# SSM table preparation: the per-group kernel-matrix product is reformulated as column-tiled matmuls with a later transpose, with matching changes to semaphore counts and Pool ordering

A Trainium2 kernel in raw Bass, reviewed for correctness before it was run.

## The reference

~~~python
import math
import jax, jax.numpy as jnp
from jax import lax
import numpy as np
D_MODEL = 1024
BATCH = 1
SEQ = 256
DEPTH = 2
D_MIX = D_MODEL
SSM_WIDTH = D_MIX // 2
SSM_CH = 16
SSM_GROUPS = SSM_WIDTH // SSM_CH
SSM_STATE = 64
GM_WIDTH = D_MIX - SSM_WIDTH
GM_HEADS = 4
GM_HEAD_DIM = GM_WIDTH // GM_HEADS
GM_CHUNK = 128
D_FF = ((8 * D_MODEL // 3 + 127) // 128) * 128
IN_COLS = SSM_WIDTH + 2 * GM_WIDTH
EPS = 1e-6
DT_MIN = 1e-3
DT_MAX = 1e-1
kernel_name = "hybrid_s5_gmlp_macaron"
def rmsnorm(x, g):
    xf = x.astype(jnp.float32)
    y = xf * lax.rsqrt(jnp.mean(xf * xf, axis=-1, keepdims=True) + EPS)
    return (y * g.astype(jnp.float32)).astype(x.dtype)
def swiglu(h, w_in, w_out):
    gu = h @ w_in
    g, u = gu[..., :D_FF], gu[..., D_FF:]
    return (jax.nn.silu(g) * u) @ w_out
def s5_group(u, a_re, a_im, log_dt, b_re, b_im, c_re, c_im, d_skip, glu_w, glu_b):
    bsz, seq = u.shape[0], u.shape[1]
    f32 = jnp.float32
    ug = u.reshape(bsz, seq, SSM_GROUPS, SSM_CH).astype(f32)
    lam = lax.complex(a_re.astype(f32), a_im.astype(f32))
    dt = jnp.exp(log_dt.astype(f32))[:, None]
    lam_bar = jnp.exp(lam * dt)
    b_mat = lax.complex(b_re.astype(f32), b_im.astype(f32))
    b_bar = ((lam_bar - 1.0) / lam)[..., None] * b_mat
    bu = jnp.einsum('blgc,gpc->blgp', ug, b_bar)
    a_elems = jnp.broadcast_to(lam_bar, (seq, SSM_GROUPS, SSM_STATE))
    def combine(left, right):
        a_l, b_l = left
        a_r, b_r = right
        return a_r * a_l, a_r * b_l + b_r
    def scan_one(bu_b):
        _, h = lax.associative_scan(combine, (a_elems, bu_b), axis=0)
        return h
    h = jax.vmap(scan_one)(bu)
    c_mat = lax.complex(c_re.astype(f32), c_im.astype(f32))
    y = jnp.einsum('blgp,gcp->blgc', h, c_mat).real + d_skip.astype(f32) * ug
    y = jax.nn.gelu(y)
    z = jnp.einsum('blgc,gce->blge', y, glu_w.astype(f32)) + glu_b.astype(f32)
    out = z[..., :SSM_CH] * jax.nn.sigmoid(z[..., SSM_CH:])
    return out.reshape(bsz, seq, SSM_WIDTH).astype(u.dtype)
def gmlp_group(u, v, v_gain, w_s, b_s):
    bsz, seq = u.shape[0], u.shape[1]
    u = jax.nn.gelu(u)
    v = jax.nn.gelu(v).reshape(bsz, seq // GM_CHUNK, GM_CHUNK, GM_HEADS, GM_HEAD_DIM)
    v = rmsnorm(v, v_gain.reshape(GM_HEADS, GM_HEAD_DIM))
    mask = jnp.tril(jnp.ones((GM_CHUNK, GM_CHUNK), dtype=bool))
    ws = jnp.where(mask[None], w_s, jnp.zeros_like(w_s))
    s = jnp.einsum('hts,bnshd->bnthd', ws, v) + b_s.T[None, None, :, :, None]
    return u * s.reshape(bsz, seq, GM_WIDTH)
def setup_inputs(seed: int = 0) -> dict:
    key = jax.random.key(seed)
    ks = jax.random.split(key, 26)
    f32 = jnp.float32
    nrm = lambda k, shape, scale: scale * jax.random.normal(k, shape, f32)
    gain = lambda k, shape: 1.0 + 0.05 * jax.random.normal(k, shape, f32)
    n_idx = jnp.arange(SSM_STATE, dtype=f32)
    return {
        "x": jax.random.normal(ks[0], (BATCH, SEQ, D_MODEL), f32),
        "norm_ffn1": gain(ks[1], (DEPTH, D_MODEL)),
        "ffn1_w_in": nrm(ks[2], (DEPTH, D_MODEL, 2 * D_FF), D_MODEL ** -0.5),
        "ffn1_w_out": nrm(ks[3], (DEPTH, D_FF, D_MODEL), D_FF ** -0.5),
        "norm_mix": gain(ks[4], (DEPTH, D_MODEL)),
        "mix_w_in": nrm(ks[5], (DEPTH, D_MODEL, IN_COLS), D_MODEL ** -0.5),
        "ssm_a_re": -0.5 + nrm(ks[6], (DEPTH, SSM_GROUPS, SSM_STATE), 0.01),
        "ssm_a_im": math.pi * n_idx + nrm(ks[7], (DEPTH, SSM_GROUPS, SSM_STATE), 0.01),
        "ssm_log_dt": jax.random.uniform(ks[8], (DEPTH, SSM_GROUPS), f32,
                                         math.log(DT_MIN), math.log(DT_MAX)),
        "ssm_b_re": nrm(ks[9], (DEPTH, SSM_GROUPS, SSM_STATE, SSM_CH), (2 * SSM_CH) ** -0.5),
        "ssm_b_im": nrm(ks[10], (DEPTH, SSM_GROUPS, SSM_STATE, SSM_CH), (2 * SSM_CH) ** -0.5),
        "ssm_c_re": nrm(ks[11], (DEPTH, SSM_GROUPS, SSM_CH, SSM_STATE), (2 * SSM_STATE) ** -0.5),
        "ssm_c_im": nrm(ks[12], (DEPTH, SSM_GROUPS, SSM_CH, SSM_STATE), (2 * SSM_STATE) ** -0.5),
        "ssm_d": nrm(ks[13], (DEPTH, SSM_GROUPS, SSM_CH), 1.0),
        "ssm_glu_w": nrm(ks[14], (DEPTH, SSM_GROUPS, SSM_CH, 2 * SSM_CH), SSM_CH ** -0.5),
        "ssm_glu_b": nrm(ks[15], (DEPTH, SSM_GROUPS, 2 * SSM_CH), 0.02),
        "gm_v_gain": gain(ks[16], (DEPTH, GM_WIDTH)),
        "gm_w_s": nrm(ks[17], (DEPTH, GM_HEADS, GM_CHUNK, GM_CHUNK), 0.5 * GM_CHUNK ** -0.5),
        "gm_b_s": 1.0 + nrm(ks[18], (DEPTH, GM_HEADS, GM_CHUNK), 0.1),
        "gain_ssm_out": gain(ks[19], (DEPTH, SSM_WIDTH)),
        "gain_gm_out": gain(ks[20], (DEPTH, GM_WIDTH)),
        "mix_w_out": nrm(ks[21], (DEPTH, D_MIX, D_MODEL), D_MIX ** -0.5),
        "norm_ffn2": gain(ks[22], (DEPTH, D_MODEL)),
        "ffn2_w_in": nrm(ks[23], (DEPTH, D_MODEL, 2 * D_FF), D_MODEL ** -0.5),
        "ffn2_w_out": nrm(ks[24], (DEPTH, D_FF, D_MODEL), D_FF ** -0.5),
        "norm_final": gain(ks[25], (D_MODEL,)),
    }
def reference(x, norm_ffn1, ffn1_w_in, ffn1_w_out, norm_mix, mix_w_in,
              ssm_a_re, ssm_a_im, ssm_log_dt, ssm_b_re, ssm_b_im, ssm_c_re, ssm_c_im,
              ssm_d, ssm_glu_w, ssm_glu_b, gm_v_gain, gm_w_s, gm_b_s,
              gain_ssm_out, gain_gm_out, mix_w_out, norm_ffn2, ffn2_w_in, ffn2_w_out,
              norm_final):
    for l in range(DEPTH):
        x = x + 0.5 * swiglu(rmsnorm(x, norm_ffn1[l]), ffn1_w_in[l], ffn1_w_out[l])
        z = rmsnorm(x, norm_mix[l]) @ mix_w_in[l]
        u_ssm = z[..., :SSM_WIDTH]
        u_gm = z[..., SSM_WIDTH:SSM_WIDTH + GM_WIDTH]
        v_gm = z[..., SSM_WIDTH + GM_WIDTH:]
        y_ssm = s5_group(u_ssm, ssm_a_re[l], ssm_a_im[l], ssm_log_dt[l],
                         ssm_b_re[l], ssm_b_im[l], ssm_c_re[l], ssm_c_im[l],
                         ssm_d[l], ssm_glu_w[l], ssm_glu_b[l])
        y_gm = gmlp_group(u_gm, v_gm, gm_v_gain[l], gm_w_s[l], gm_b_s[l])
        y = jnp.concatenate([rmsnorm(y_ssm, gain_ssm_out[l]),
                             rmsnorm(y_gm, gain_gm_out[l])], axis=-1)
        x = x + y @ mix_w_out[l]
        x = x + 0.5 * swiglu(rmsnorm(x, norm_ffn2[l]), ffn2_w_in[l], ffn2_w_out[l])
    return rmsnorm(x, norm_final)
_drawn_inputs = setup_inputs
def setup_inputs(seed=0):
    import zlib
    import numpy as np
    out = dict(_drawn_inputs(seed))
    spreads = {}
    factors = {'ssm_a_re': 200.0,
     'ssm_glu_b': 2.83,
     'gm_v_gain': 5.142,
     'norm_ffn2': 2.919,
     'ssm_a_im': 26.688,
     'ssm_log_dt': 26.976,
     'ssm_b_re': 35.792,
     'ssm_b_im': 36.144,
     'ssm_c_re': 36.472,
     'ssm_c_im': 36.96}
    for name, (base, spread) in spreads.items():
        noise = np.random.default_rng([zlib.crc32(name.encode()), seed]).standard_normal(out[name].shape)
        drawn = base * np.exp(spread * noise) if base else spread * noise
        out[name] = __import__('jax').numpy.asarray(drawn.astype(out[name].dtype))
    for name, factor in factors.items():
        out[name] = (out[name] * factor).astype(out[name].dtype)
    return out
~~~

## The kernel before

This version passed the check below.

Parts that the change does not touch are left out, as marked.

~~~python
import math
from contextlib import ExitStack
import numpy as np
import concourse.bass as bass
from concourse import mybir
F32 = mybir.dt.float32
F32R = mybir.dt.float32r
I32 = mybir.dt.int32
ALU = mybir.AluOpType
ACT = mybir.ActivationFunctionType
AXX = mybir.AxisListType.X
DEPTH, L, D, P = 2, 256, 1024, 128
FF = 2816
KT = D // P
FT = FF // P
UB = FF // 256
G, CH, ST = 32, 16, 64
NQ = G // 2
T = 4
NC = L // T
HEADS = 4
EPS = 1e-6
RAW, RING = 3, 4
UP1, DN1 = 0, 4 * UB
IN, OUT = DN1 + FT, DN1 + FT + 12
UP2 = OUT + KT
DN2 = UP2 + 4 * UB
HALVES = DN2 + FT
UPS, DNS = (UP1, UP2), (DN1, DN2)
GAIN_OUT = 3 * KT * DEPTH
GAINS = GAIN_OUT + 2 * 4 * DEPTH
PREP = 7
LOADS, LATE = 8, 3
PREP_SMALL = (0, 0)
GROUP_AT = ((9, 14, 16, 18), (11, 14, 16, 18))
SLOT_GM, SLOT_SSM = (4, 5, 6, 7), (0, 1, 4, 5)
ACC_FFN1, ACC_GM, ACC_SSM, ACC_FFN2 = range(4)
def half(l, h):
    return l * HALVES + h
def residuals(l, a):
    return 4 * (4 * l + a)
def sums(l, a):
    return 3 * (4 * l + a)
def norm_no(l, i):
    return 3 * l + i
def banks_of_stages():
    roles, out = (0, 1, 2, 3), {}
    for l in range(DEPTH):
        for stage in ("ffn1", "mix", "ffn2"):
            out[l, stage] = roles
            c0, c1, t0, t1 = roles
            roles = (c1, c0, t0, t1) if stage == "mix" else (t1, c1, c0, t0)
    out[DEPTH, "end"] = roles
    return out
ROLES = banks_of_stages()
def build(nc, a, out):
    stack = ExitStack()
    with stack:
        def sb(name, shape, dt=F32):
            return stack.enter_context(nc.sbuf_tensor(name, shape, dt))
        def sem(name):
            return stack.enter_context(nc.semaphore(name))
        with ExitStack() as first_use:
            h_hi = first_use.enter_context(nc.sbuf_tensor("h_hi", [P, FT, L], F32R))
            h_lo = first_use.enter_context(nc.sbuf_tensor("h_lo", [P, FT, L], F32R))
        u_blk = sb("u_blk", [P, NQ, 2, 32])
        t1 = sb("t1", [P, NQ, NC])
        t2 = sb("t2", [P, NQ, NC])
        t3 = sb("t3", [P, NQ, NC])
        ug = sb("ug", [P, 2, 512])
        vg = sb("vg", [P, 2, 512])
        vn = sb("vn", [P, 2, 512])
        rest = sb("rest", [P, 2 * FT * L - 7 * 1024])
        with ExitStack() as first_use:
            bp = first_use.enter_context(nc.sbuf_tensor("bp", [P, 4, 2, 4, T, CH], F32))
            b_raw = first_use.enter_context(nc.sbuf_tensor("b_raw", [P, 2, NQ, CH], F32))
        h_re = sb("h_re", [P, NQ, NC + 1])
        h_im = sb("h_im", [P, NQ, NC + 1])
        pad = sb("pad", [P, (10240 - 8 * NQ * (NC + 1)) // 4])
        raw = sb("raw", [P, RAW, 2048])
        w_hi = sb("w_hi", [P, RING, 1024], F32R)
# ... lines 82 to 87 left out
        junk = [sil[:, t].rearrange("p h m -> p (h m)") for t in range(2)]
        cw = sb("cw", [P, 2, NQ, T + 1, 2, CH])
        eb = sb("eb", [P, NQ, 2, P])
        gfin = eb[:, 0:4].rearrange("p q r m -> p (q r m)")
        kt_w = sb("kt_w", [P, NQ, T, 32])
        cosn = sb("cosn", [P, NQ, NC])
        sinn = sb("sinn", [P, NQ, NC])
        decay = sb("decay", [P, NQ, NC])
        gw = sb("gw", [P, HEADS, 2, P])
        ws_raw = sb("ws_raw", [P, HEADS, P])
        ws_p = cosn[:].rearrange("p q n -> p (q n)")[:, 0:HEADS * P].rearrange("p (i s) -> p i s", i=HEADS)
        ws_t = ws_raw
        vgain = sb("vgain", [P, 512])
        ident = sb("ident", [P, P])
        neg_half = sb("neg_half", [P, 1])
        neg_one = sb("neg_one", [P, 1])
        gain_rows = ws_p[0:GAINS, 0, :]
        gains = sb("gains", [P, GAINS])
        ssq = sb("ssq", [P, 4])
        ms_c = sb("ms_c", [P, 2])
        rstd_c = sb("rstd_c", [P, 2])
        w1 = sb("w1", [P, 2, 4, T, 2, CH])
        m_sb = sb("m_sb", [P, NQ, 32])
        cd = bp[:, 0:2].rearrange("p a r b s c -> p (a r b s c)").rearrange(
            "p (e r q c) -> p e r q c", e=2, r=2, c=CH)
        pt1 = sb("pt1", [P, NQ * 32])
        pt2 = sb("pt2", [P, NQ * 32])
        spk = decay[0:16].rearrange("p q n -> p (q n)")[:, 0:4 * P].rearrange("p (i m) -> p i m", i=4)
        c_raw = pt1[:].rearrange("p (i q m) -> p i q m", i=2, q=2)
        sraw = sb("sraw", [16, 34])
        gb_raw = sb("gb_raw", [2 * HEADS, P])
        bs_raw = sb("bs_raw", [HEADS, P])
        bs_p = sb("bs_p", [HEADS, P])
        sv = sb("sv", [P, 76])
        sc = sb("sc", [P, 36, NQ])
        ki = sb("ki", [P, 2 * NQ], I32)
        vss = sb("vss", [P, 8])
        vms = sb("vms", [P, 8])
        vrs = sb("vrs", [P, 8])
        oss = sb("oss", [P, 2])
        oms = sb("oms", [P, 4])
        ors = sb("ors", [P, 4])
        bank = [stack.enter_context(nc.psum_tensor(f"bank{i}", [P, 512], F32)) for i in range(8)]
# ... lines 131 to 143 left out
        pool_chain = sem("pool_chain")
        small_done, w1_done, prep_mm, prep_ev = sem("small_done"), sem("w1_done"), sem("prep_mm"), sem("prep_ev")
        msb_done, ktw_done, tables_done, gw_full = sem("msb_done"), sem("ktw_done"), sem("tables_done"), sem("gw_full")
        ku_done = sem("ku_done")
# ... lines 148 to 293 left out
        def _(pe):
# ... lines 295 to 328 left out
            def up_block(l, j, b):
                f = 2 * l + j
                pair = ROLES[l, stage_of(2 * j)][b % 2]
                if b > 1:
                    pe.wait_ge(hid_done, 2 * UB * f + 2 * (b - 2) + 2)
                for hh in range(4):
                    wide_half(l, 2 * j, UPS[j] + 4 * b + hh, hh, b == 0, pair)
                    if hh == 1 and b:
                        hidden_turn(l, j, b - 1)
                    if hh == 1 and f < DEPTH and b == PREP_SMALL[f] + 1:
                        prep_small(f, bank[2 * ROLES[l, stage_of(2 * j)][3]])
            def hidden_turn(l, j, b):
                f = 2 * l + j
                t0 = ROLES[l, stage_of(2 * j)][2]
                pe.wait_ge(hid_done, 2 * UB * f + 2 * b + 2)
                if b > 1:
                    pe.wait_ge(hlo_done, UB * f + b - 1)
                for ft in range(2):
                    for h in range(2):
                        c = ft * L + h * P
                        ins = nc.tensor.transpose(bank[2 * t0 + b % 2][:, c:c + P],
                                                  hid[:, b % 2, h, ft * P:ft * P + P], ident[:, :])
                ins.then_inc(hT_done, 1)
            def rows_part(s, a_hi, a_lo, pairs, first, last, parts):
                for c, h in parts:
                    tok = slice(h * P, h * P + P)
                    w = slice(c * 512, c * 512 + 512)
                    ins = three(bank[2 * pairs[c] + h][:, :], a_hi[:, tok], a_lo[:, tok],
                                w_hi[:, s, w], w_lo[:, s, w], first, last)
                return ins
            def rows_half(s, a_hi, a_lo, pairs, first, last):
                return rows_part(s, a_hi, a_lo, pairs, first, last, ((0, 0), (0, 1), (1, 0), (1, 1)))
            def last_rows(l, h, a_of, pairs, c, t, final):
                tok, w = slice(t * P, t * P + P), slice(c * 512, c * 512 + 512)
                for q in range(2):
                    s = half(l, h + q) % RING
                    a_hi, a_lo = a_of(q)
                    ins = three(bank[2 * pairs[c] + t][:, :], a_hi[:, tok], a_lo[:, tok],
                                w_hi[:, s, w], w_lo[:, s, w], False, q == 1)
                    if c and t:
                        ins.then_inc(half_done, 1)
                    elif q:
                        ins.then_inc(acc_done, 1)
            def stage_end(l, h, a_of, pairs, nxt):
                for q in range(2):
                    pe.wait_ge(lo_done, half(l, h + q) + 1)
                last_rows(l, h, a_of, pairs, 0, 0, nxt is None)
                if nxt is None:
                    last_rows(l, h, a_of, pairs, 1, 0, True)
                    last_rows(l, h, a_of, pairs, 0, 1, True)
                    last_rows(l, h, a_of, pairs, 1, 1, True)
                    return
                last_rows(l, h, a_of, pairs, 0, 1, False)
                x_turn(*nxt, 0, 0)
                last_rows(l, h, a_of, pairs, 1, 0, False)
                x_turn(*nxt, 0, 1)
                last_rows(l, h, a_of, pairs, 1, 1, False)
                x_turn(*nxt, 1, 0)
            def prep_small(p, o):
                pe.wait_ge(small_done, p * 2 + 1)
                for i in range(4):
                    nc.tensor.transpose(o[:, 16 * i:16 * i + 16], spk[:, i, :], ident[0:16, 0:16])
                nc.tensor.transpose(o[:, 64:72], gb_raw[:, :], ident[0:8, 0:8])
                nc.tensor.transpose(o[:, 72:76], bs_p[:, :], ident[0:4, 0:4]).then_inc(prep_mm, 1)
            def prep_c(p, o):
                pe.wait_ge(c_full, p * 128 + 128)
                for i in range(2):
                    for q8 in range(2):
                        ins = nc.tensor.transpose(o[:, (2 * i + q8) * P:(2 * i + q8 + 1) * P],
                                                  c_raw[:, i, q8, :], ident[:, :])
                ins.then_inc(prep_mm, 1)
            def prep_ws(p, o):
                pe.wait_ge(prep_ev, p * PREP + 1)
                pe.wait_ge(small_done, p * 2 + 2)
                for i in range(HEADS):
                    ins = nc.tensor.transpose(o[:, i * P:(i + 1) * P], ws_p[:, i, :], ident[:, :])
                ins.then_inc(prep_mm, 1)
            def prep_group(p, n, o_w, o_m):
                pe.wait_ge(prep_ev, p * PREP + 3 + n)
                pe.wait_ge(w1_done, p * 4 + n + 1)
                for k in range(2):
                    for q in range(4):
                        nc.tensor.transpose(o_w[k][:, q * P:(q + 1) * P],
                                            w1[:, k, q].rearrange("p s g c -> p (s g c)"), ident[:, :])
                for q in range(4):
                    for r in range(2):
                        ins = mm(o_m[:, q * 32:(q + 1) * 32],
                                 w1[:, r, q].rearrange("p s g c -> p (s g c)"),
                                 cw[:, r, n * 4 + q, 0, :, :].rearrange("p g c -> p (g c)"),
                                 start=r == 0, stop=r == 1)
                ins.then_inc(prep_mm, 1)
            def ffn(l, j):
                f = 2 * l + j
                c0, c1, t0, t1_ = ROLES[l, stage_of(2 * j)]
                for b in range(UB):
                    up_block(l, j, b)
                    if f < DEPTH:
                        if f == b == 0:
                            pe.wait_ge(gain_full, 16 * 4)
                            nc.tensor.transpose(bank[2 * t1_ + 1][:, 0:GAINS], gain_rows,
                                                ident[0:GAINS, 0:GAINS]).then_inc(gain_t, 1)
                        if f == 0 and b == 1:
                            pe.wait_ge(gain_done, 2)
                        if b == PREP_SMALL[f] + 1:
                            prep_c(f, bank[2 * t1_ + 1])
                        if b == 8:
                            prep_ws(f, bank[2 * t1_])
                pairs = (t1_, c1)
                if f < DEPTH:
                    pe.wait_ge(prep_ev, f * PREP + 3)
                pe.wait_ge(hid_done, 2 * UB * f + 2 * (UB - 2) + 2)
                for k in range(FT - 2):
                    h = DNS[j] + k
                    pe.wait_ge(hlo_done, UB * f + k // 2 + 1)
                    pe.wait_ge(lo_done, half(l, h) + 1)
                    rows_half(half(l, h) % RING, h_hi[:, k, :], h_lo[:, k, :], pairs, k == 0, False).then_inc(half_done, 1)
                    if k == 1:
                        hidden_turn(l, j, UB - 1)
                    if f < DEPTH and k in GROUP_AT[f]:
                        n = GROUP_AT[f].index(k)
                        if n == 0:
                            pe.wait_ge(hlo_done, UB * f + UB)
                        prep_group(f, n, (bank[2 * c0], bank[2 * c0 + 1]), bank[2 * t0])
                if f < DEPTH:
                    pe.wait_ge(prep_ev, f * PREP + PREP)
                pe.wait_ge(hlo_done, UB * f + UB)
                nxt = (l, 1) if j == 0 else (l + 1, 0) if l + 1 < DEPTH else None
                stage_end(l, DNS[j] + FT - 2, lambda q: (h_hi[:, FT - 2 + q, :], h_lo[:, FT - 2 + q, :]), pairs, nxt)
            def in_block(l, b, part):
                c0, c1, t0, t1_ = ROLES[l, "mix"]
                for hh in part:
                    wide_half(l, 1, IN + 4 * b + hh, hh, b == 0, (c0, c1, c0)[b])
            def mix(l):
                c0, c1, t0, t1_ = ROLES[l, "mix"]
                e = [[bank[2 * t + hf] for hf in range(2)] for t in (t0, t1_)]
                in_block(l, 0, range(4))
                in_block(l, 1, range(1))
                pe.wait_ge(u_done, l * 2 + 2)
                pe.wait_ge(prep_ev, l * PREP + PREP)
                for hf in range(2):
                    for r in range(2):
                        for q8 in range(8):
                            q = 8 * hf + q8
                            ins = mm(e[r][hf][:, q8 * NC:(q8 + 1) * NC], eb[:, q, r, :],
                                     u_blk[:, q].rearrange("p h n -> p (h n)"), start=True, stop=True)
                    ins.then_inc(e_done, 1)
                in_block(l, 1, range(1, 4))
                pe.wait_ge(zs_done, l * 2 + 2)
                in_block(l, 2, range(4))
                y = (bank[2 * t0], bank[2 * t0 + 1])
                def y_sum(hf, weights, rows, first, last):
                    for q8 in range(8):
                        q = 8 * hf + q8
                        ins = mm(y[hf][:, q8 * NC:(q8 + 1) * NC], weights(q), rows(q), start=first and q8 == 0,
                                 stop=last, skip_group_check=True)
                    return ins
                pe.wait_ge(rot_done, l * 8 + 8)
                pe.wait_ge(ktw_done, l * 10 + 10)
                for hf in range(2):
                    y_sum(hf, lambda q: kt_w[:, q].rearrange("p j c -> p (j c)"),
                          lambda q: u_blk[:, q].rearrange("p h n -> p (h n)"), True, False)
                pe.wait_ge(v_done, l * 2 + 2)
                pe.wait_ge(vn_done, l * 8 + 8)
                for i in range(HEADS):
                    ins = mm(bank[2 * c1 + i // 2][:, (i % 2) * L:(i % 2) * L + L], ws_t[:, i, :],
                             vn[:, :, i * P:(i + 1) * P], start=True, stop=True)
                ins.then_inc(s_done, 1)
                def y_states(hf):
# ... lines 497 to 500 left out
                    y_sum(hf, lambda q: cw[:, 1, q, 1:T + 1].rearrange("p j g c -> p (j g c)"),
                          lambda q: h_im[:, q, 0:NC], False, True).then_inc(y_done, 1)
                def y_turn(src, pair):
                    for i in range(HEADS):
# ... lines 505 to 512 left out
                y_states(1)
                def out_rows(k, tile, n, pairs, first, last):
                    h = OUT + k
                    pe.wait_ge(lo_done, half(l, h) + 1)
# ... lines 517 to 523 left out
                pe.wait_ge(yg_done, l * 2 + 2)
                rows_part(s, x_hi[:, 4, :], x_lo[:, 4, :], (t0, t1_), True, False, ((0, 1),)).then_inc(half_done, 1)
                out_rows(1, 5, 2, (t0, t1_), False, False).then_inc(half_done, 1)
                pe.wait_ge(ug_done, l * 2 + 2)
                pe.wait_ge(yt_done, l * 4 + 4)
                y_turn(ug, c0)
                out_rows(2, 6, 3, (t0, t1_), False, False).then_inc(half_done, 1)
                pe.wait_ge(gw_full, (l + 1) * 16 * 16)
                for i in range(HEADS):
# ... lines 533 to 540 left out
                for c in range(2):
                    for t in range(2):
                        tok, w = slice(t * P, t * P + P), slice(c * 512, c * 512 + 512)
                        ins = three(bank[2 * (t0, t1_)[c] + t][:, :], x_hi[:, 7, tok], x_lo[:, 7, tok],
                                    w_hi[:, s, w], w_lo[:, s, w], False, True)
                        ins.then_inc(half_done if c and t else acc_done, 1)
                pe.wait_ge(ylo_done, l * 8 + 8)
                for k in range(2):
                    out_rows(4 + k, SLOT_SSM[k], 5 + k, (c1, c0), k == 0, False).then_inc(half_done, 1)
                pe.wait_ge(x_done, residuals(l, ACC_GM) + 4)
                pe.wait_ge(oadd_done, l + 1)
# ... lines 552 to 561 left out
            nc.tensor.transpose(bank[0][:, 0:KT * DEPTH], gain_rows[0:KT * DEPTH],
                                ident[0:KT * DEPTH, 0:KT * DEPTH]).then_inc(gain_t, 1)
            x_turn(0, 0, 0, 0)
            x_turn(0, 0, 0, 1)
# ... lines 566 to 572 left out
        def _(act):
            A = nc.scalar.activation
            def split(l, h):
# ... lines 576 to 585 left out
                if n >= RING:
                    act.wait_ge(half_done, n - RING + 1)
                A(w_hi[:, n % RING, :], raw[:, s, (n % 2) * 1024:(n % 2) * 1024 + 1024], ACT.Copy).then_inc(hi_done, 1)
            def x_split(l, i, c):
                pair = ROLES[l, stage_of(i)][2 + c]
                for j in range(4):
                    k = 4 * c + j
                    act.wait_ge(xT_done, 4 * norm_no(l, i) + k // 2 + 1)
                    A(x_hi[:, k, :], turned(pair, j), ACT.Copy, scale=gain_of(l, i, k)).then_inc(xhi_done, 1)
            def squares(l, i, c, t):
                if l + i == 0:
                    act.wait_ge(x_full[c][t], 16 * T)
                else:
                    act.wait_ge(x_done, residuals(*came_from(l, i)) + (2 * t + c if l == DEPTH else 2 * c + t) + 1)
                if c:
                    act.wait_ge(sq_done, 4 * norm_no(l, i) + (2 * t if l == DEPTH else t) + 1)
                A(junk[t], x[:, t, c * 512:c * 512 + 512], ACT.Square, scale=1.0 / math.sqrt(D),
                  accum_out=ssq[:, 2 * c + t:2 * c + t + 1]).then_inc(sq_done, 1)
# ... lines 604 to 614 left out
            def gate(l, j, b):
# ... lines 616 to 620 left out
                if b > 1:
                    act.wait_ge(hid_done, 2 * UB * f + 2 * (b - 2) + 2)
                for t in range(2):
                    A(sil[:, b % 2, t, :], bank[2 * pair + t][:, 0:256], ACT.Silu,
                      scale=rstd_c[:, t:t + 1]).then_inc(sil_done, 1)
            def hidden_hi(l, j, b):
                t0 = ROLES[l, stage_of(2 * j)][2]
                act.wait_ge(hT_done, UB * (2 * l + j) + b + 1)
                A(h_hi[:, 2 * b:2 * b + 2, :].rearrange("p k c -> p (k c)"), bank[2 * t0 + b % 2][:, :],
                  ACT.Copy).then_inc(hhi_done, 1)
            def prep_small(p, o):
                act.wait_ge(prep_mm, p * PREP + 1)
                A(sv[:, :], o[:, 0:76], ACT.Copy).then_inc(prep_ev, 1)
            def prep_c(p, o):
                act.wait_ge(prep_mm, p * PREP + 2)
                A(cd[:, 0, 0].rearrange("p q c -> p (q c)"), o[:, 0:256], ACT.Copy)
                A(cd[:, 0, 1].rearrange("p q c -> p (q c)"), o[:, 256:512], ACT.Copy, scale=-1.0).then_inc(prep_ev, 1)
            def prep_ws(p, o):
                act.wait_ge(prep_mm, p * PREP + 3)
                A(ws_t[:].rearrange("p i (j n) -> p i j n", j=T),
                  o.rearrange("p (i n j) -> p i j n", i=HEADS, j=T), ACT.Copy).then_inc(prep_ev, 1)
            def prep_group(p, n, o_w, o_m):
                q = slice(n * 4, n * 4 + 4)
                act.wait_ge(prep_mm, p * PREP + 4 + n)
                for k in range(2):
                    A(eb[:, q, k, :], o_w[k].rearrange("p (q m) -> p q m", q=4), ACT.Copy)
                A(m_sb[:, q, :], o_m[:, 0:P].rearrange("p (q m) -> p q m", q=4), ACT.Copy).then_inc(prep_ev, 1)
            def ffn(l, j):
                f = 2 * l + j
                c0, c1, t0, t1_ = ROLES[l, stage_of(2 * j)]
                norm_in(l, 2 * j, UPS[j])
                for h in range(4, 4 * UB + FT + 2):
                    if h % 4 == 3 and 7 <= h < 7 + 4 * UB:
                        gate(l, j, (h - 7) // 4)
                    split(l, UPS[j] + h)
                    if h % 4 == 1 and 9 <= h < 9 + 4 * UB:
                        hidden_hi(l, j, (h - 9) // 4)
                    if f < DEPTH:
                        if f == 0 and h == 7:
                            act.wait_ge(gain_t, 2)
                            A(gains[:, KT * DEPTH:GAINS], bank[2 * t1_ + 1][:, KT * DEPTH:GAINS],
                              ACT.Copy).then_inc(gain_done, 1)
                        if h == 4 * PREP_SMALL[f] + 9:
                            prep_small(f, bank[2 * t1_])
                        if h == 4 * PREP_SMALL[f] + 11:
                            prep_c(f, bank[2 * t1_ + 1])
                        if h == 4 * 8 + 7:
                            prep_ws(f, bank[2 * t1_][:, :])
                        if h - 4 * UB - 3 in GROUP_AT[f]:
                            prep_group(f, GROUP_AT[f].index(h - 4 * UB - 3),
                                       (bank[2 * c0][:, :], bank[2 * c0 + 1][:, :]), bank[2 * t0])
            def mix(l):
                c0, c1, t0, t1_ = ROLES[l, "mix"]
                norm_in(l, 1, IN)
                for h in range(4, 7):
                    split(l, IN + h)
                act.wait_ge(rstd_done, norm_no(l, 1) + 1)
                act.wait_ge(half_done, half(l, IN + 3) + 1)
                for t in range(2):
                    A(zs(t), bank[2 * c0 + t][:, :], ACT.Copy, scale=rstd_c[:, t:t + 1]).then_inc(zs_done, 1)
                split(l, IN + 7)
                split(l, IN + 8)
                act.wait_ge(msb_done, l + 1)
                for j in range(T):
                    for s in range(j + 1):
                        r = 32 * (T - 1 - (j - s))
                        A(kt_w[32 * s:32 * s + 32, :, j, :], m_sb[r:r + 32, :, :], ACT.Copy).then_inc(ktw_done, 1)
                split(l, IN + 9)
                split(l, IN + 10)
# ... lines 690 to 699 left out
                for t in range(2):
                    for i in range(HEADS):
                        w = slice(i * P, i * P + P)
                        A(vn[:, t, w], vg[:, t, w], ACT.Copy,
                          scale=vrs[:, t * HEADS + i:t * HEADS + i + 1]).then_inc(vn_done, 1)
                split(l, OUT + 1)
                split(l, OUT + 2)
                act.wait_ge(half_done, half(l, IN + 11) + 1)
                for t in range(2):
                    A(ug[:, t, :], bank[2 * c0 + t][:, :], ACT.Gelu_apprx_tanh, scale=rstd_c[:, t:t + 1]).then_inc(ug_done, 1)
                split(l, OUT + 3)
                def y_gelu(hf):
# ... lines 712 to 715 left out
                for i in range(HEADS):
                    act.wait_ge(yT_done, l * 4 + i // 2 + 1)
                    A(x_hi[:, SLOT_GM[i], :], turned(t1_, i), ACT.Copy, scale=gain_out_of(l, 1, i)).then_inc(yhi_done, 1)
                y_gelu(1)
                for t in range(2):
# ... lines 721 to 723 left out
                for i in range(HEADS):
                    act.wait_ge(yT_done, l * 4 + 2 + i // 2 + 1)
                    A(by_channel(t2, i), turned(c0, i), ACT.Copy).then_inc(yc_done, 1)
                split(l, OUT + 6)
                for k in range(2):
                    act.wait_ge(z_done, l * 2 + k + 1)
                    for i in range(2 * k, 2 * k + 2):
                        A(by_channel(t3, i), turned(c0, i), ACT.Sigmoid, bias=sv[:, 68 + i:69 + i]).then_inc(sig_done, 1)
                    for i in range(2 * k, 2 * k + 2):
                        act.wait_ge(o_done, l * 4 + i + 1)
# ... lines 734 to 744 left out
            act.wait_ge(gain_t, 1)
            A(gains[:, 0:KT * DEPTH], bank[0][:, 0:KT * DEPTH], ACT.Copy).then_inc(gain_done, 1)
            act.wait_ge(gain_done, 1)
            split(0, 0)
# ... lines 749 to 760 left out
        def _(dve):
            TT, TS, STT = nc.vector.tensor_tensor, nc.vector.tensor_scalar, nc.vector.scalar_tensor_tensor
# ... lines 763 to 772 left out
            def residual(l, acc, pair, last_half, c, t, scale, final=False):
                if c and t:
                    dve.wait_ge(half_done, half(l, last_half) + 1)
                else:
                    dve.wait_ge(acc_done, sums(l, acc) + (2 * t + c if final else 2 * c + t) + 1)
                xb = x[:, t, c * 512:c * 512 + 512]
                STT(xb, bank[2 * pair + t][:, :], scale, xb, ALU.mult, ALU.add).then_inc(x_done, 1)
            def x_rest(l, i, k):
                pair = ROLES[l, stage_of(i)][2 + k // 4]
                dve.wait_ge(xhi_done, 8 * norm_no(l, i) + k // 2 * 2 + 2)
                STT(x_lo[:, k, :], turned(pair, k % 4), gain_of(l, i, k), x_hi[:, k, :].bitcast(F32),
                    ALU.mult, ALU.subtract).then_inc(xlo_done, 1)
            def mean(n, t0=0, t1=2):
                STT(ms_c[:, t0:t1], ssq[:, t0:t1], EPS, ssq[:, 2 + t0:2 + t1], ALU.add, ALU.add).then_inc(ms_done, 1)
            def norm_in(l, i, h, acc, scales, last_half):
                if l + i:
# ... lines 789 to 808 left out
            def hidden(l, j, b):
# ... lines 810 to 813 left out
                if b > 1:
                    dve.wait_ge(hT_done, UB * f + b - 1)
                for t in range(2):
                    dve.wait_ge(sil_done, 2 * UB * f + 2 * b + t + 1)
                    STT(hid[:, b % 2, t, :], bank[2 * pair + t][:, 256:512], rstd_c[:, t:t + 1], sil[:, b % 2, t, :],
                        ALU.mult, ALU.mult).then_inc(hid_done, 1)
            def hidden_lo(l, j, b):
                t0 = ROLES[l, stage_of(2 * j)][2]
                dve.wait_ge(hhi_done, UB * (2 * l + j) + b + 1)
                TT(h_lo[:, 2 * b:2 * b + 2, :].rearrange("p k c -> p (k c)"), bank[2 * t0 + b % 2][:, :],
                   h_hi[:, 2 * b:2 * b + 2, :].rearrange("p k c -> p (k c)").bitcast(F32),
# ... lines 825 to 836 left out
            def mix(l):
# ... lines 838 to 847 left out
                def turn_in(hf):
# ... lines 849 to 853 left out
                    TT(t2[:, q, :], e_im, cosn[:, q, :], ALU.mult).then_inc(rot_done, 1)
                    TT(h_re[:, q, 1:NC + 1], e_re, sinn[:, q, :], ALU.mult).then_inc(rot_done, 1)
                def scan(hf):
                    q = slice(8 * hf, 8 * hf + 8)
# ... lines 858 to 864 left out
                def turn_out(hf):
                    q = slice(8 * hf, 8 * hf + 8)
                    dve.wait_ge(scan_done, l * 4 + 2 * hf + 2)
                    TT(h_re[:, q, 1:NC + 1], t3[:, q, :], cosn[:, q, :], ALU.mult).then_inc(un_done, 1)
                    TT(t2[:, q, :], t1[:, q, :], sinn[:, q, :], ALU.mult).then_inc(un_done, 1)
                    TT(h_im[:, q, 1:NC + 1], t3[:, q, :], sinn[:, q, :], ALU.mult).then_inc(un_done, 1)
                    dve.wait_ge(un_done, l * 8 + 4 * hf + 3)
                    TT(t3[:, q, :], t1[:, q, :], cosn[:, q, :], ALU.mult).then_inc(un_done, 1)
# ... lines 873 to 960 left out
        def _(pool):
# ... lines 962 to 990 left out
            MAGIC = 12582912.0
# ... lines 992 to 1028 left out
            def prep_rest(p):
                pool.wait_ge(prep_ev, p * PREP + 1)
                are, aim = sv[:, 0:16], sv[:, 16:32]
                exp(S(0), sv[:, 32:48])
# ... lines 1033 to 1078 left out
                tt(S(32), S(32), S(33), ALU.mult)
                pool.wait_ge(prep_ev, p * PREP + 2)
                pool.wait_ge(late_full, p * (LATE * 16) + LATE * 16)
                lr, li, nli = spread(S(27), CH), spread(S(28), CH), spread(S(35), CH)
# ... lines 1083 to 1100 left out
                for s in (2, 1, 0):
                    cmul(bps(0, s), bps(1, s), four(lr), four(li), bps(0, s + 1), bps(1, s + 1), u4, v4)
                def make_tables(n, last):
                    if n == 1:
                        pool.wait_ge(prep_ev, p * PREP + 3)
                        link(nc.gpsimd.memset(cosn[:, :, 0:1], 1.0))
                        link(nc.gpsimd.memset(sinn[:, :, 0:1], 0.0))
                        copy(S(0), S(24))
                        copy(S(1), S(26))
                    while n < last:
# ... lines 1111 to 1113 left out
                        n *= 2
                        if n < NC:
                            cmul(S(2), S(3), S(0), S(1), S(0), S(1), S(5), S(6))
                            copy(S(0), S(2))
                            copy(S(1), S(3))
                    if n == NC:
                        copy(decay[:, :, :], spread(S(29), NC))
                        nc.gpsimd.memset(decay[:, :, 0:1], 0.0).then_inc(tables_done, 1)
                for i in range(4):
                    if i:
                        pool.wait_ge(prep_mm, p * PREP + 3 + i)
                    for g2 in range(2):
                        rows = slice(ST * g2, ST * g2 + ST)
                        dst = w1[rows, :, :, :, g2, :].rearrange("p r q s c -> p (r q s) c")
                        ins = nc.gpsimd.tensor_copy(dst, bp[rows, i].rearrange("p r q s c -> p (r q s) c"))
                        if g2:
                            ins.then_inc(w1_done, 1)
                            pool.wait_ge(w1_done, p * 4 + i + 1)
                        else:
                            link(ins)
                    if i == 0:
                        make_tables(1, 16)
                    elif i == 1:
                        make_tables(16, 32)
                pool.wait_ge(prep_ev, p * PREP + PREP)
                dg = pt1[96:128, :].rearrange("p (q c) -> p q c", c=32)
                tt(dg, ident[96:128, 96:128].unsqueeze(1).broadcast_to([32, NQ, 32]),
                   spread(sv[96:128, 48:64], 32), ALU.mult)
                nc.gpsimd.tensor_tensor(m_sb[96:128, :, :], m_sb[96:128, :, :], dg, ALU.add).then_inc(msb_done, 1)
                pool.wait_ge(msb_done, p + 1)
                make_tables(32, NC)
            def mix(l):
                c = slice(1, NC + 1)
                norm(norm_no(l, 1))
                pool.wait_ge(half_done, half(l, DN1 + FT - 1) + 1)
                link(nc.gpsimd.memset(h_re[:, :, 0:1], 0.0))
                nc.gpsimd.memset(h_im[:, :, 0:1], 0.0).then_inc(ku_done, 1)
                for hf in range(2):
                    q = slice(8 * hf, 8 * hf + 8)
                    pool.wait_ge(rot_done, l * 8 + 4 * hf + 2)
                    nc.gpsimd.tensor_tensor(t1[:, q, :], t1[:, q, :], t3[:, q, :], ALU.add).then_inc(turn_done, 1)
                    pool.wait_ge(rot_done, l * 8 + 4 * hf + 4)
                    nc.gpsimd.tensor_tensor(t2[:, q, :], t2[:, q, :], h_re[:, q, c], ALU.subtract).then_inc(turn_done, 1)
                def state(hf):
                    q = slice(8 * hf, 8 * hf + 8)
                    pool.wait_ge(un_done, l * 8 + 4 * hf + 2)
                    nc.gpsimd.tensor_tensor(h_re[:, q, c], h_re[:, q, c], t2[:, q, :], ALU.subtract).then_inc(re_done, 1)
                    pool.wait_ge(un_done, l * 8 + 4 * hf + 4)
                    nc.gpsimd.tensor_tensor(h_im[:, q, c], h_im[:, q, c], t3[:, q, :], ALU.add).then_inc(im_done, 1)
# ... lines 1163 to 1178 left out
                norm(norm_no(l, 2))
            link(nc.gpsimd.memset(ident[:, :], 0.0))
            link(nc.gpsimd.affine_select(out=ident[:, :], in_=ident[:, :], compare_op=ALU.not_equal, fill=1.0,
                                         base=0, pattern=[[-1, P]], channel_multiplier=1))
# ... lines 1183 to 1204 left out
_INS = ["x", "norm_ffn1", "ffn1_w_in", "ffn1_w_out", "norm_mix", "mix_w_in", "ssm_a_re", "ssm_a_im", "ssm_log_dt",
        "ssm_b_re", "ssm_b_im", "ssm_c_re", "ssm_c_im", "ssm_d", "ssm_glu_w", "ssm_glu_b", "gm_v_gain", "gm_w_s",
        "gm_b_s", "gain_ssm_out", "gain_gm_out", "mix_w_out", "norm_ffn2", "ffn2_w_in", "ffn2_w_out", "norm_final"]
def kernel(**inputs):
# ... lines 1209 to 1212 left out
    aps = {n: nc.dram_tensor(f"in_{n}", arrays[f"in_{n}"].shape, F32, kind="ExternalInput").ap() for n in _INS}
    out = nc.dram_tensor("out", (1, L, D), F32, kind="ExternalOutput").ap()
# ... lines 1215 to 1218 left out
~~~

## The change

The small product of `w1` and `cw` that feeds `m_sb` used the wide `w1` block as the stationary operand and streamed only 32 columns per matmul. The new version makes the 32-column `cw` block stationary and places four such products in four column tiles of one PSUM bank. ACT stages the result in `m_raw`, and PE transposes it one group later, so the extra step hides behind the next group. An eighth prep step drains the last group. The waits at the end of the FFN move to just before the banks are reused, and the last table doubling on Pool runs before the wait for `m_sb`.

~~~diff
--- before.py
+++ after.py
@@ -28,9 +28,9 @@
 HALVES = DN2 + FT
 UPS, DNS = (UP1, UP2), (DN1, DN2)
 GAIN_OUT = 3 * KT * DEPTH
 GAINS = GAIN_OUT + 2 * 4 * DEPTH
-PREP = 7
+PREP = 8
 LOADS, LATE = 8, 3
 PREP_SMALL = (0, 0)
 GROUP_AT = ((9, 14, 16, 18), (11, 14, 16, 18))
 SLOT_GM, SLOT_SSM = (4, 5, 6, 7), (0, 1, 4, 5)
@@ -107,8 +107,9 @@
         ms_c = sb("ms_c", [P, 2])
         rstd_c = sb("rstd_c", [P, 2])
         w1 = sb("w1", [P, 2, 4, T, 2, CH])
         m_sb = sb("m_sb", [P, NQ, 32])
+        m_raw = sb("m_raw", [P, P])
         cd = bp[:, 0:2].rearrange("p a r b s c -> p (a r b s c)").rearrange(
             "p (e r q c) -> p e r q c", e=2, r=2, c=CH)
         pt1 = sb("pt1", [P, NQ * 32])
         pt2 = sb("pt2", [P, NQ * 32])
@@ -368,9 +369,9 @@
                     if c and t:
                         ins.then_inc(half_done, 1)
                     elif q:
                         ins.then_inc(acc_done, 1)
-            def stage_end(l, h, a_of, pairs, nxt):
+            def stage_end(l, h, a_of, pairs, nxt, prep=None):
                 for q in range(2):
                     pe.wait_ge(lo_done, half(l, h + q) + 1)
                 last_rows(l, h, a_of, pairs, 0, 0, nxt is None)
                 if nxt is None:
@@ -378,12 +379,16 @@
                     last_rows(l, h, a_of, pairs, 0, 1, True)
                     last_rows(l, h, a_of, pairs, 1, 1, True)
                     return
                 last_rows(l, h, a_of, pairs, 0, 1, False)
+                if prep is not None:
+                    pe.wait_ge(prep_ev, prep * PREP + PREP - 1)
                 x_turn(*nxt, 0, 0)
                 last_rows(l, h, a_of, pairs, 1, 0, False)
                 x_turn(*nxt, 0, 1)
                 last_rows(l, h, a_of, pairs, 1, 1, False)
+                if prep is not None:
+                    pe.wait_ge(prep_ev, prep * PREP + PREP)
                 x_turn(*nxt, 1, 0)
             def prep_small(p, o):
                 pe.wait_ge(small_done, p * 2 + 1)
                 for i in range(4):
@@ -402,21 +407,25 @@
                 pe.wait_ge(small_done, p * 2 + 2)
                 for i in range(HEADS):
                     ins = nc.tensor.transpose(o[:, i * P:(i + 1) * P], ws_p[:, i, :], ident[:, :])
                 ins.then_inc(prep_mm, 1)
-            def prep_group(p, n, o_w, o_m):
+            def m_turn(o_m):
+                return nc.tensor.transpose(o_m[:, 0:P], m_raw[:, :], ident[:, :])
+            def prep_group(p, n, o_w, o_x, o_m):
                 pe.wait_ge(prep_ev, p * PREP + 3 + n)
+                if n:
+                    m_turn(o_m)
                 pe.wait_ge(w1_done, p * 4 + n + 1)
                 for k in range(2):
                     for q in range(4):
                         nc.tensor.transpose(o_w[k][:, q * P:(q + 1) * P],
                                             w1[:, k, q].rearrange("p s g c -> p (s g c)"), ident[:, :])
-                for q in range(4):
-                    for r in range(2):
-                        ins = mm(o_m[:, q * 32:(q + 1) * 32],
+                for r in range(2):
+                    for q in range(4):
+                        ins = mm(o_x[32 * q:32 * q + 32, 0:P],
+                                 cw[:, r, n * 4 + q, 0, :, :].rearrange("p g c -> p (g c)"),
                                  w1[:, r, q].rearrange("p s g c -> p (s g c)"),
-                                 cw[:, r, n * 4 + q, 0, :, :].rearrange("p g c -> p (g c)"),
-                                 start=r == 0, stop=r == 1)
+                                 start=r == 0, stop=r == 1, tile_position=(0, 32 * q))
                 ins.then_inc(prep_mm, 1)
             def ffn(l, j):
                 f = 2 * l + j
                 c0, c1, t0, t1_ = ROLES[l, stage_of(2 * j)]
@@ -447,14 +456,16 @@
                     if f < DEPTH and k in GROUP_AT[f]:
                         n = GROUP_AT[f].index(k)
                         if n == 0:
                             pe.wait_ge(hlo_done, UB * f + UB)
-                        prep_group(f, n, (bank[2 * c0], bank[2 * c0 + 1]), bank[2 * t0])
-                if f < DEPTH:
-                    pe.wait_ge(prep_ev, f * PREP + PREP)
+                        prep_group(f, n, (bank[2 * c0], bank[2 * c0 + 1]), bank[2 * t0 + 1], bank[2 * t0])
+                    if f < DEPTH and k == FT - 3:
+                        pe.wait_ge(prep_ev, f * PREP + PREP - 1)
+                        m_turn(bank[2 * t0]).then_inc(prep_mm, 1)
                 pe.wait_ge(hlo_done, UB * f + UB)
                 nxt = (l, 1) if j == 0 else (l + 1, 0) if l + 1 < DEPTH else None
-                stage_end(l, DNS[j] + FT - 2, lambda q: (h_hi[:, FT - 2 + q, :], h_lo[:, FT - 2 + q, :]), pairs, nxt)
+                stage_end(l, DNS[j] + FT - 2, lambda q: (h_hi[:, FT - 2 + q, :], h_lo[:, FT - 2 + q, :]), pairs, nxt,
+                          f if f < DEPTH else None)
             def in_block(l, b, part):
                 c0, c1, t0, t1_ = ROLES[l, "mix"]
                 for hh in part:
                     wide_half(l, 1, IN + 4 * b + hh, hh, b == 0, (c0, c1, c0)[b])
@@ -638,14 +649,18 @@
             def prep_ws(p, o):
                 act.wait_ge(prep_mm, p * PREP + 3)
                 A(ws_t[:].rearrange("p i (j n) -> p i j n", j=T),
                   o.rearrange("p (i n j) -> p i j n", i=HEADS, j=T), ACT.Copy).then_inc(prep_ev, 1)
-            def prep_group(p, n, o_w, o_m):
+            def m_copy(n, o_m):
+                return A(m_sb[:, n * 4:n * 4 + 4, :], o_m[:, 0:P].rearrange("p (q m) -> p q m", q=4), ACT.Copy)
+            def prep_group(p, n, o_w, o_x, o_m):
                 q = slice(n * 4, n * 4 + 4)
                 act.wait_ge(prep_mm, p * PREP + 4 + n)
                 for k in range(2):
                     A(eb[:, q, k, :], o_w[k].rearrange("p (q m) -> p q m", q=4), ACT.Copy)
-                A(m_sb[:, q, :], o_m[:, 0:P].rearrange("p (q m) -> p q m", q=4), ACT.Copy).then_inc(prep_ev, 1)
+                if n:
+                    m_copy(n - 1, o_m)
+                A(m_raw[:, :], o_x[:, 0:P], ACT.Copy).then_inc(prep_ev, 1)
             def ffn(l, j):
                 f = 2 * l + j
                 c0, c1, t0, t1_ = ROLES[l, stage_of(2 * j)]
                 norm_in(l, 2 * j, UPS[j])
@@ -667,9 +682,12 @@
                         if h == 4 * 8 + 7:
                             prep_ws(f, bank[2 * t1_][:, :])
                         if h - 4 * UB - 3 in GROUP_AT[f]:
                             prep_group(f, GROUP_AT[f].index(h - 4 * UB - 3),
-                                       (bank[2 * c0][:, :], bank[2 * c0 + 1][:, :]), bank[2 * t0])
+                                       (bank[2 * c0][:, :], bank[2 * c0 + 1][:, :]), bank[2 * t0 + 1], bank[2 * t0])
+                        if h - 4 * UB - 3 == FT - 3:
+                            act.wait_ge(prep_mm, f * PREP + PREP)
+                            m_copy(3, bank[2 * t0]).then_inc(prep_ev, 1)
             def mix(l):
                 c0, c1, t0, t1_ = ROLES[l, "mix"]
                 norm_in(l, 1, IN)
                 for h in range(4, 7):
@@ -1134,15 +1152,15 @@
                     if i == 0:
                         make_tables(1, 16)
                     elif i == 1:
                         make_tables(16, 32)
+                make_tables(32, NC)
                 pool.wait_ge(prep_ev, p * PREP + PREP)
                 dg = pt1[96:128, :].rearrange("p (q c) -> p q c", c=32)
                 tt(dg, ident[96:128, 96:128].unsqueeze(1).broadcast_to([32, NQ, 32]),
                    spread(sv[96:128, 48:64], 32), ALU.mult)
                 nc.gpsimd.tensor_tensor(m_sb[96:128, :, :], m_sb[96:128, :, :], dg, ALU.add).then_inc(msb_done, 1)
                 pool.wait_ge(msb_done, p + 1)
-                make_tables(32, NC)
             def mix(l):
                 c = slice(1, NC + 1)
                 norm(norm_no(l, 1))
                 pool.wait_ge(half_done, half(l, DN1 + FT - 1) + 1)
~~~

## The check

The check is the build for the chip, then a run in the instruction-level simulator with its race detector on. The run must end, and the outputs must be finite and agree with the reference within bounds. The ways it can end:

A. it passes
B. a data race: two accesses to the same memory (SBUF, PSUM or DRAM) that nothing orders, a PSUM bank conflict among them
C. a semaphore race: a wait that different increments can meet, or an increment or clear that is not ordered with a wait and can change what the wait sees
D. deadlock or hang: instructions wait on each other for ever, whether the build finds the cycle, the simulator stops, or the run times out
E. NaN or inf turns up in an output or on the way
F. wrong values: finite, but they differ from the reference by more than the check allows
G. a read of memory that was never written or still holds another tile's data, or an access out of bounds
H. the build refuses the kernel: no space, an operand or instruction that the hardware rules do not allow, or a check of the builder such as low-precision accumulation
I. the chip stops the program with an error

## The review, before the run

**Algebra.** The old output was `o_m[m, 32q+c] = Σ w1[k,m]·cw[k,c]`. The new `o_x[32q+c, m]` holds the same sums with the operands swapped. The transpose of `m_raw` returns them to `o_m[m, 32q+c]`, which `m_copy` splits with `q=4` as before. All 128×128 elements of `o_x` are written before they are read.

**Accumulation in `o_x`.** With `r` outside, four groups are open at once in one bank. Each sits on its own 32 partitions. The Trainium skill's PSUM page says `first_mm` clears the bank only on the quadrants written, so `start` for q=1 does not clear the bits for q=0. The stationary block has K=128 and M=32, so `tile_position=(0, 32 * q)` matches the output's start partition. What remains is whether the group check and the unseen `mm` helper accept this. `mm` already forwards `skip_group_check`, so extra keywords probably pass.

**Counts.** `prep_mm` per layer is small, c, ws, four groups and the last turn, 8 in all. `prep_ev` has the same eight. `PREP = 8` matches both, and layer 1 starts from 8. Group n waits for `prep_ev` 3+n, ACT waits for `prep_mm` 4+n, and Pool's reuse of `w1` waits for 3+i; all still name the right event.

**`m_raw`.** ACT writes it for group n-1 and increments `prep_ev` to 3+n. PE waits for that value before `m_turn`. ACT overwrites it only after `prep_mm` 4+n, which follows that turn in PE order.

**`o_m`, `bank[2*t0]`.** `m_copy(n-1)` precedes the incrementing copy on ACT, so PE's next wait covers it. The last turn waits for `PREP - 1` = 7, after `m_copy(2)`.

**`o_x`, `bank[2*t0+1]`.** Its earlier user is `hidden_turn` for odd b. The wait `hlo_done, UB * f + UB` at n=0 closes that. Later groups wait for the `m_raw` copy that read it.

**Stage end.** The next stage's turn pairs are the old `c0` and then the old `t0`. `x_turn(*nxt, 0, …)` needs the `eb` copies, done at 7. `x_turn(*nxt, 1, 0)` needs `m_copy(3)`, done at 8 and waited for just above it. The `last_rows` banks are `t1_` and `c1`, untouched by the four groups and the last turn.

**Deadlock.** The last down trip is k=19=FT-3. ACT reaches its partner at h=4·UB+22, inside `range(4, 4*UB+FT+2)`. The preceding `split` needs `half_done` only through k=18, which PE gives before group 3. PE's wait for 7 is met at h=4·UB+21. ACT's wait for 8 needs only PE's k=19. No cycle.

**Pool order.** `make_tables(32, NC)` needs no result of the groups. Its scalars come from the previous doubling, and `cosn` was freed by `prep_ev` 3. If `pt1` is its temporary, the chained operations finish before `dg` overwrites it. The diagonal add waits for all eight evictions, so `m_sb` is complete.

**Least trust.** `tables_done` now precedes the last use of `pt1` by `dg`, and `c_raw` lives in `pt1`. An unseen layer-1 load ordered only by `tables_done` would now race. More likely it is issued after layer 0's mix, where ACT has waited for `msb_done` and later `hi_done` counts carry that order.

**Space.** Visible tensors plus the likely hidden ones (`w_lo`, `x`, `x_hi`, `x_lo`, `hid`, `sil`) come to about 226.5 KB of the 229,376 active bytes per partition. `m_raw` adds 512 bytes and should fit. The old kernel already exceeded 208 KiB, so the DMA scratch is evidently not reserved in full.

**Numerics.** These stay fp32, with the same two-term accumulation over r and an identity transpose of finite values.

A 0.75, B 0.07, C 0.02, D 0.02, E 0.01, F 0.03, G 0.01, H 0.08, I 0.01

Forecast: A.

## The result

The version failed with a data race.

~~~text
RaceCondition: Serialization hazard (Pool instruction with Q7 core 6 writing SBUF partitions 96-111 then Pool instruction with Q7 core 0 writing SBUF partitions 96-111): the earlier instruction is Pool instruction #278 and engine Pool is only synchronized with Pool instructions through #277 when the current instruction issues; two Q7 cores both reading, or both writing, the same 16 SBUF partitions at the same time can corrupt data and hang the Pool engine (seen on trn2 hardware). Make the Pool engine wait for the earlier instruction's completion before it issues the current one.
Earlier instruction:
I-8810 :  PL Memset wait:S[pool_chain]>=257 out=[dt.float32@decay_set:[[1024, 128], [64, 16]]] mode=Const constant=0  update:S[tables_done]++1
Current instruction:
I-8812 :  PL TensorTensor wait:S[prep_ev]>=8 out=[dt.float32@pt1_set+49152:[[512, 32], [1, 512]]] in=[dt.float32@ident_set+12384:[[128, 32], [0, 16], [1, 32]], dt.float32@sv_set+7344:[[76, 32], [1, 16], [0, 32]]] op=AluOpType.mult  update:S[pool_chain]++1
~~~

## The repair

A later version passed the same check. Against the failing version:

~~~diff
--- before.py
+++ after.py
@@ -1148,18 +1148,19 @@
                             ins.then_inc(w1_done, 1)
                             pool.wait_ge(w1_done, p * 4 + i + 1)
                         else:
                             link(ins)
                     if i == 0:
                         make_tables(1, 16)
                     elif i == 1:
                         make_tables(16, 32)
                 make_tables(32, NC)
+                pool.wait_ge(tables_done, p + 1)
                 pool.wait_ge(prep_ev, p * PREP + PREP)
                 dg = pt1[96:128, :].rearrange("p (q c) -> p q c", c=32)
                 tt(dg, ident[96:128, 96:128].unsqueeze(1).broadcast_to([32, NQ, 32]),
                    spread(sv[96:128, 48:64], 32), ALU.mult)
                 nc.gpsimd.tensor_tensor(m_sb[96:128, :, :], m_sb[96:128, :, :], dg, ALU.add).then_inc(msb_done, 1)
                 pool.wait_ge(msb_done, p + 1)
             def mix(l):
                 c = slice(1, NC + 1)
                 norm(norm_no(l, 1))
~~~

## Why

**The fault.** The change moves `make_tables(32, NC)` from after the diagonal add to before it. With NC = 64 this is the call that reaches `n == NC`, so it ends in `nc.gpsimd.memset(decay[:, :, 0:1], 0.0).then_inc(tables_done, 1)`. That memset is not passed to `link`. Its completion goes to `tables_done` only, and Pool does not wait on that before `dg`.

The next Pool data instruction is now the `tt` that writes `dg`, which is `pt1[96:128, :]`. Before it stands only `pool.wait_ge(prep_ev, p * PREP + PREP)`. In the message this is `prep_ev` >= 8, so p = 0.

**Why that wait does not order the memset.** `prep_ev` is raised by ACT, after PE work. In the printed code the last thing PE needs from Pool there is `w1_done` for i = 3. Pool posts that before `make_tables(32, NC)` begins, so the eighth `prep_ev` can arrive whatever the memset is doing.

**The arithmetic of the message.** The memset waits for `pool_chain` >= 257, which covers what precedes it: "only synchronized with Pool instructions through #277". The memset is #278 and nothing covers it. It spans 128 partitions, and the tool gives core 6 partitions 96-111. The `dg` instruction starts at partition 96 with 32 partitions, and the tool gives its first 16, again 96-111, to core 0. Two Q7 cores may then write the same 16 partitions at once. No byte overlaps, since `decay` and `pt1` are separate tensors. The hazard lies in the partitions.

**Why the old order passed.** Before `dg` the last Pool instruction was the second `w1` copy of i = 3. Pool waited for it with `pool.wait_ge(w1_done, p * 4 + i + 1)`. After the diagonal add, `pool.wait_ge(msb_done, p + 1)` stood between work on partitions 96-127 and `make_tables` on all 128. Both changes of partition range were fenced. The memset then came last in the preparation. What Pool issues next is not printed; the printed `mix` begins with `norm`, whose body is left out. Full-partition work there, keeping the same split, would explain why no complaint arose.

**The repair.** Its only line is `pool.wait_ge(tables_done, p + 1)` before the `prep_ev` wait. Each preparation calls `make_tables` three times, up to 16, 32 and NC. Only the last raises `tables_done`, so p + 1 is exactly that preparation's memset. Pool cannot issue `dg` until the memset has completed on every core. This is a real completion wait on the instruction the tool named, so it cures the hazard. By the code, Pool waits for its own earlier instruction, so no cycle is added.

**What had nothing to do with it.** The column-tiled product, `m_raw`, the later transpose, `PREP = 8` and the split waits in `stage_end` stay unchanged in the version that passed.

**Not settled.** The run stopped at the first hazard. The bodies of `link` and `tt` are left out, so how they wait is read from the tool's lines. Chaining the memset might serve as well, provided `tables_done` is still raised for whoever else waits on it (not run).

## On a chip

It could do harm: the tool message says such an overlap can corrupt data and hang the Pool engine, seen on trn2 hardware, and the Trainium skill's GPSIMD reference says consecutive Pool instructions are no barrier between Q7 cores. That reference measured the stale-read form and describes a fixed core-to-partition split, so the write-write form with core 0 at partition 96 rests on the tool message alone. Whether the two instructions would really meet here is not run; a `prep_ev` wait that happens to end late could hide it.

## The review in hindsight

The review missed it and gave B only 0.07. The gap is under "Pool order": "If `pt1` is its temporary, the chained operations finish before `dg` overwrites it." That sentence holds for the chained operations, which the tool counts as synchronized through #277. It does not ask whether every operation in `make_tables` is chained, and it looks only at shared bytes.

The printed code shows one that is not. The last operation is `nc.gpsimd.memset(decay[:, :, 0:1], 0.0).then_inc(tables_done, 1)`, without `link`, and after the move the next Pool write starts at partition 96.

The diff held a second clue. In the old order `pool.wait_ge(msb_done, p + 1)`, a wait by Pool on its own increment, separated the partition-96 work from `make_tables`. Asking why that wait existed, and whether the reversed order had its counterpart, could have led to the missing `tables_done` wait.

"Least trust" came close by naming `tables_done` and `dg`, but it looked for an unseen load into `pt1` and not at Pool against itself. The count of `prep_ev`, the bank ownership, the `m_raw` ordering and the column tiles held up: the repaired version keeps them all and passed.

## What to carry to other kernels

Reads of partitions that a different core wrote need the same check. A Pool instruction whose increment goes to another semaphore drops out of the chain, so the next Pool instruction may need its own wait on that semaphore. A wait by an engine on its own increment is a fence: when code crosses it, find out what it guarded, be it data or a change of partitions, and whether the new order needs one too.
